# A change to a kernel

A Trainium2 kernel in Tile for eight cores. Each change is traced through the code before it is run; then its result is given, and at the end why.

## The inputs

From the reference program:

~~~python
D_MODEL = 1024
BATCH = 1
SEQ = 512
DEPTH = 1
DEC_BATCH = 1
DEC_SEQ = 256
PAST_LEN = 128
GRID_W = 64
EPS = 1e-6
POOL_WIDTH = D_MODEL // 2
POOL_WINDOWS = (2, 4, 8, 16)
POOL_GROUPS = len(POOL_WINDOWS)
POOL_GROUP_DIM = POOL_WIDTH // POOL_GROUPS
HEAD_DIM = 64
N_Q_HEADS = 8
N_KV_HEADS = 2
GQA_GROUP = N_Q_HEADS // N_KV_HEADS
ATTN_WIDTH = N_Q_HEADS * HEAD_DIM
KV_WIDTH = N_KV_HEADS * HEAD_DIM
MIX_WIDTH = POOL_WIDTH + ATTN_WIDTH
IN_WIDTH = POOL_WIDTH + ATTN_WIDTH + 2 * KV_WIDTH
ROPE_HALF = HEAD_DIM // 2
ROPE_THETA = 10000.0
ATTN_SCALE = 1.0 / math.sqrt(HEAD_DIM)
Q_BLOCK = 128
PEER_HEADS = 8
PEER_NKEYS = 128
PEER_EXPERTS = PEER_NKEYS * PEER_NKEYS
PEER_KEY_DIM = 256
PEER_HALF = PEER_KEY_DIM // 2
PEER_TOPK = 16
PEER_CHUNK = 128
kernel_name = "hymba_pool_gqa_peer_encoder"
_drawn_inputs = setup_float32
def setup_float32(seed: int = 0) -> dict:
    key = jax.random.key(0)
    ks = jax.random.split(key, 15)
    f32 = jnp.float32
    nrm = lambda k, shape, s: jax.random.normal(k, shape, f32) * s
    return {
        "x_prompt": nrm(ks[0], (BATCH, SEQ, D_MODEL), 1.0),
        "x_sample": nrm(ks[1], (DEC_BATCH, DEC_SEQ, D_MODEL), 1.0),
        "norm1_g": 1.0 + nrm(ks[2], (DEPTH, D_MODEL), 0.02),
        "w_in": nrm(ks[3], (DEPTH, D_MODEL, IN_WIDTH), D_MODEL ** -0.5),
        "pool_w": nrm(ks[4], (DEPTH, POOL_GROUPS, POOL_GROUP_DIM, POOL_GROUP_DIM), POOL_GROUP_DIM ** -0.5),
        "pool_scale": 1.0 + nrm(ks[5], (DEPTH, POOL_WIDTH), 0.02),
        "q_norm_g": 1.0 + nrm(ks[6], (DEPTH, HEAD_DIM), 0.02),
        "k_norm_g": 1.0 + nrm(ks[7], (DEPTH, HEAD_DIM), 0.02),
        "w_out": nrm(ks[8], (DEPTH, MIX_WIDTH, D_MODEL), MIX_WIDTH ** -0.5),
        "norm2_g": 1.0 + nrm(ks[9], (DEPTH, D_MODEL), 0.02),
        "peer_wq": nrm(ks[10], (DEPTH, D_MODEL, PEER_HEADS * PEER_KEY_DIM), D_MODEL ** -0.5),
        "peer_subkeys": nrm(ks[11], (DEPTH, PEER_HEADS, 2, PEER_NKEYS, PEER_HALF), PEER_HALF ** -0.5),
        "peer_u": nrm(ks[12], (DEPTH, PEER_EXPERTS, D_MODEL), D_MODEL ** -0.5),
        "peer_v": nrm(ks[13], (DEPTH, PEER_EXPERTS, D_MODEL), PEER_HEADS ** -0.5),
    }
def setup_float32(seed=0):
    import zlib
    import numpy as np
    out = dict(_drawn_inputs(seed))
    spreads = {}
    factors = {'norm1_g': 2.779, 'pool_scale': 8.216, 'q_norm_g': 8.0, 'k_norm_g': 8.0, 'norm2_g': 21.362}
    for name, (base, spread) in spreads.items():
        noise = np.random.default_rng([zlib.crc32(name.encode()), seed]).standard_normal(out[name].shape)
        drawn = base * np.exp(spread * noise) if base else spread * noise
        out[name] = __import__('jax').numpy.asarray(drawn.astype(out[name].dtype))
    for name, factor in factors.items():
        out[name] = (out[name] * factor).astype(out[name].dtype)
    return out
def setup_inputs():
    return {k: jnp.asarray(v).astype(jnp.bfloat16) for k, v in setup_float32(0).items()}
~~~

## The kernel

This version passes the check below. Parts that the changes do not touch are left out, as marked.

~~~python
import numpy as np
from concourse import mybir, bass
F32 = mybir.dt.float32
F16 = mybir.dt.float16
BF16 = mybir.dt.bfloat16
I32 = mybir.dt.int32
ALU = mybir.AluOpType
ACTF = mybir.ActivationFunctionType
AX = mybir.AxisListType
GROUPS = [list(range(8))]
NC = 8
PP, SS = 64, 32
T = PP + SS
# ... lines 14 to 16 left out
NCAND = sum((a1 - a0) * n for a0, a1, n in STAIR)
# ... lines 18 to 25 left out
SORD = np.concatenate([np.arange(0, SS, 2), np.arange(1, SS, 2)])
def rope_tables():
    inv = 1.0 / (10000.0 ** (np.arange(0, 32, 2, dtype=np.float32) / 32))
    tab = np.zeros((NC, T, 128), np.float32)
    for c in range(NC):
        pos = np.concatenate([PP * c + np.arange(PP), SS * c + SORD])
        row, col = (pos // 64).astype(np.float32), (pos % 64).astype(np.float32)
# ... lines 33 to 37 left out
def band_tables():
    tab = np.zeros((NC, 128, 4, T), np.float32)
    for c in range(NC):
        for n, own, base_row, halo_row, col0 in ((512, PP, 0, T, 0), (256, SS, PP, T + 16, PP)):
            start = own * c
            order = np.arange(own) if own == PP else SORD
# ... lines 44 to 57 left out
def bc(ap, shape, axis):
    return ap.unsqueeze(axis).to_broadcast(shape)
def kernel(tc, ins, outs):
    nc = tc.nc
    v, s, g, pe, sp = nc.vector, nc.scalar, nc.gpsimd, nc.tensor, nc.sync
# ... lines 63 to 65 left out
    xp, xs_in = ins["x_prompt"], ins["x_sample"]
# ... lines 67 to 69 left out
    with ExitStack() as es:
        cp = es.enter_context(tc.sbuf_pool(name="const", bufs=1))
        big = es.enter_context(tc.sbuf_pool(name="big", bufs=1))
        pa = es.enter_context(tc.psum_pool(name="psA", bufs=2))
        pb = es.enter_context(tc.psum_pool(name="psB", bufs=4))
        kvP_all = big.tile([128, 2, NC, PP], F16, name="kvP_all")
        kvS_all = big.tile([128, 2, NC, SS], F16, name="kvS_all")
        xnP_all = big.tile([128, NC, 8, PP], F16, name="xnP_all")
        xnS_all = big.tile([128, NC, 8, SS], F16, name="xnS_all")
        sel = big.tile([128, 3, T], F16, name="sel")
        G_all = [big.tile([128, NC, 256], F16, name=f"G_all{j}") for j in range(6)]
        rcv = [big.tile([128, NC, 128], F16, name=f"rcv{j}") for j in range(6)]
        xnP_f, xnS_f = (t[:].rearrange("p r k t -> p (r k t)").bitcast(BF16) for t in (xnP_all, xnS_all))
        fin_all = [(xnP_f if j < 4 else xnS_f)[:, 1024 * (j % 4):1024 * (j % 4) + 1024].rearrange("p (r c) -> p r c", r=NC)
                   for j in range(6)]
        shared = [kvP_all, kvS_all, xnP_all, xnS_all, sel] + G_all + rcv
        cc = es.enter_context(tc.collective(replica_groups=GROUPS, sems=5 + 20, shared_outs=[t[:] for t in shared]))
        es.enter_context(tc.manual_schedule())
        sems = iter(cc.sems)
        def send(dst_ap, src_ap, **pat):
            sem = next(sems)
            n = cc.remote_dma_broadcast_einops(dst_ap, src_ap, remote_sem=sem, **pat)
            return lambda: cc.wait_inc(sem, n, acquire=[dst_ap])
        s.preload_act_table_set("natural_log_exp_and_others")
        id16t = cp.tile([128, 128], F16, name="id16t")
# ... lines 95 to 100 stand in the diff
        xh = cp.tile([32, 1024], BF16, name="xh")
        s.dma_start(out=xh[0:8, :], in_=xp[0, bass.ds(left * PP + PP - 8, 8), :])
        s.dma_start(out=xh[8:16, :], in_=xp[0, bass.ds(right * PP, 8), :])
# ... lines 104 to 118 stand in the diff
            sp.dma_start(out=wA[:, 4 * i:4 * i + 4, 0:512], in_=wi_r[:, 4 * i:4 * i + 4, 0:512])
        qkg = cp.tile([T, 2, 64], BF16, name="qkg")
        def load_g(i, nm, n):
            g.dma_start(out=grow[i][0:n, :], in_=ins[nm][0, :].rearrange("(k p) -> k p", p=128))
        load_g(0, "norm1_g", 8)
        g.dma_start(out=qkg[:, 1, :], in_=ins["k_norm_g"][0, :].partition_broadcast(T))
        g.dma_start(out=qkg[:, 0, :], in_=ins["q_norm_g"][0, :].partition_broadcast(T))
        pid = g.partition_id()
        band = cp.tile([128, 4, T], F16, name="band")
        g.dma_start(out=band[:], in_=band_d[bass.ds(pid, 1), :, :, :].rearrange("o p w f -> (o p) w f"))
        load_g(2, "pool_scale", 4)
        load_g(1, "norm2_g", 8)
        pw = cp.tile([128, 4, 128], BF16, name="pw")
        g.dma_start(out=pw[:], in_=pool_w[0].rearrange("g i o -> i g o"))
        u_r = u[0].rearrange("(a p) d -> p a d", p=128)
        uR = []
        for j in range(6):
            f = G_all[j][:].rearrange("p r f -> p (r f)").bitcast(BF16)
            uR += [f[:, 0:1024], f[:, 1024:2048]]
        uR += [rcv[j][:].rearrange("p r f -> p (r f)").bitcast(BF16) for j in range(4)]
        def load_u(eng, i):
            if i < 6:
                f = G_all[i][:].rearrange("p r f -> p (r f)").bitcast(BF16).rearrange("p (a d) -> p a d", a=2)
                eng.dma_start(out=f, in_=u_r[:, 2 * i:2 * i + 2, :])
            else:
                for a in (2 * i, 2 * i + 1):
                    eng.dma_start(out=uR[a], in_=u_r[:, a, :])
        wB = big.tile([128, 8, 1024], BF16, name="wB", tag="wB")
# ... lines 147 to 149 left out
        eps = cp.tile([128, 1], F32, name="eps")
        v.memset(eps[:], EPS)
        ln64 = cp.tile([128, 1], F32, name="ln64")
        v.memset(ln64[:], -4.1588830833596715)
        ones = cp.tile([128, 128], BF16, name="ones")
        v.memset(ones[:], 1.0)
        idb = cp.tile([128, 128], BF16, name="idb")
        idf = cp.tile([128, 128], F32, name="idf")
        iota8 = cp.tile([128, 128, 8], F16, name="iota8")
        iotai = cp.tile([128, 4, 128], I32, name="iotai")
        uT = [big.tile([128, 8, 128], BF16, name=f"uT{a}") for a in range(16)]
        skT = big.tile([128, 2, 128], BF16, name="skT")
        half = [0]
        def fill(eng, n=1):
            for _ in range(n):
                a, h = divmod(half[0], 2)
                if a == 16:
                    return
                pt = pb.tile([128, 4, 128], BF16, name="ptu", tag="b")
                for k in range(4):
                    pe.transpose(pt[:, k, :], uR[a][:, (4 * h + k) * 128:(4 * h + k + 1) * 128], idb[:])
                (s.copy if eng is s else v.tensor_copy)(uT[a][:, 4 * h:4 * h + 4], pt[:])
                half[0] += 1
        wsrc = cp.tile([128, 512], BF16, name="wsrc")
        v.memset(wsrc[:], 0.0)
        def warm(n):
            pt = pb.tile([128, 512], F32, name="warm", tag="b")
            for _ in range(n):
                pe.matmul(pt[:], wsrc[:, 0:128], wsrc[:], start=True, stop=True)
        warm(8)
        x1s = cp.tile([128, T, 8], F32, name="x1s")
        xnTP = cp.tile([128, 8, PP], F16, name="xnTP")
        xnTS = cp.tile([128, 8, SS], F16, name="xnTS")
        kvT = [cp.tile([128, 2, n], F16, name=f"kvT{n}") for n in (PP, SS)]
        with tc.sbuf_pool(name="mixer", bufs=1) as mp:
            v.tensor_copy(idb[:], id16)
            def gain(i, n):
                pg = pb.tile([128, n], BF16, name="pg", tag="b")
                pe.transpose(pg[:], grow[i][0:n, :], idb[0:n, 0:n])
                gT = cp.tile([128, n], F32, name=f"gT{i}")
                v.tensor_copy(gT[:], pg[:])
                return gT[:]
            g1 = gain(0, 8)
            hT = []
            for i in (0, 1):
                xT = pb.tile([128, 4, T], F32, name="xT", tag="b")
                for k in range(4):
                    pe.matmul(xT[:, k, :], x[0:T, (4 * i + k) * 128:(4 * i + k + 1) * 128], id16[0:T, 0:T], start=True, stop=True)
                h = mp.tile([128, 4, 128], F16, name=f"hT{i}")
                v.tensor_tensor(h[:, :, 0:T], xT[:], bc(g1[:, 4 * i:4 * i + 4], [128, 4, T], 2), ALU.mult)
                hT.append(h)
            junk = mp.tile([128, 1024], BF16, name="junk")
            ss1 = mp.tile([T, 1], F32, name="ss1")
            s.activation(junk[0:T, :], x[0:T, :], ACTF.Square, accum_out=ss1[:])
            L1 = mp.tile([T, 1], F32, name="L1")
            s.activation(L1[:], ss1[:], ACTF.Ln, scale=1.0 / 1024, bias=eps[0:T, :])
            rsq = mp.tile([T, 1], F32, name="rsq")
            s.activation(rsq[:], L1[:], ACTF.Exp, scale=-1.0, bias=ln64[0:T, :])
            rs1 = mp.tile([T, 1], F32, name="rs1")
            s.activation(rs1[:], L1[:], ACTF.Exp, scale=-0.5)
            lrs = mp.tile([T, 1], F32, name="lrs")
            v.tensor_scalar(lrs[:], L1[:], -0.5, None, ALU.mult)
            tabs = [mp.tile([T, 2, 64], F32, name=f"tabs{i}") for i in (0, 1)]
            def make_tabs(i, sc):
                v.scalar_tensor_tensor(tabs[i][:, 0, :], rope[:, 0:64], sc, qkg[:, i, :], ALU.mult, ALU.mult)
                for b in (0, 1):
                    f = lambda ap, bb: ap.rearrange("p (c b f) -> p c b f", c=2, b=2)[:, :, bb, :]
                    v.scalar_tensor_tensor(f(tabs[i][:, 1, :], b), f(rope[:, 64:128], b), sc, f(qkg[:, i, :], 1 - b),
                                           ALU.mult, ALU.mult)
            make_tabs(1, 1.0)
            make_tabs(0, 0.125)
# ... lines 221 to 226 stand in the diff
            for i in (0, 1):
                v.tensor_tensor(hT[i][:, :, T:128], xhT[:, 4 * i:4 * i + 4], bc(g1[:, 4 * i:4 * i + 4], [128, 4, 32], 2), ALU.mult)
            ssh = mp.tile([128, 1], F32, name="ssh")
            rs0 = mp.tile([128, 1], F32, name="rs0")
            s.copy(rs0[0:T, :], rs1[:])
            s.activation(junk[T:128, :], xh[:], ACTF.Square, accum_out=ssh[T:128, :])
            def rope_parts(z, nh, ti, nm, between=None):
                t1 = mp.tile([T, nh, 64], F32, name="t1" + nm)
                t2 = mp.tile([T, nh, 64], F32, name="t2" + nm)
                for b in (0, 1):
                    f = lambda ap, bb: ap.rearrange("p (h c b f) -> p h c b f", c=2, b=2, f=16)[:, :, :, bb, :]
                    sn = f(tabs[ti][:, 1, :], b).to_broadcast([T, nh, 2, 16])
                    v.tensor_tensor(f(t2[:].rearrange("p h d -> p (h d)"), b), f(z, 1 - b), sn, ALU.mult)
                if between:
                    between()
                v.tensor_tensor(t1[:], z.rearrange("p (h d) -> p h d", d=64),
                                bc(tabs[ti][:, 0, :], [T, nh, 64], 1), ALU.mult)
                v.tensor_tensor(t1[:], t1[:], t2[:], ALU.add)
                return t1
            def head_scale(ss, nh, nm):
                rr = mp.tile([T, nh], F32, name="rr" + nm)
                s.activation(rr[:], ss, ACTF.Ln, scale=rsq[:], bias=eps[0:T, :])
                s.activation(rr[:], rr[:], ACTF.Exp, scale=-0.5, bias=lrs[:])
                return rr
            kv16 = mp.tile([T, 2, 128], F16, name="kv16")
            ssk = mp.tile([T, 2], F32, name="ssk")
            for h in (0, 1):
                s.activation(junk[0:T, 0:64], zK[:, 64 * h:64 * h + 64], ACTF.Square, accum_out=ssk[:, h:h + 1])
            s.activation(kv16[:, 1, :], zK[:, 128:256], ACTF.Copy, scale=rs1[:])
            rrk = head_scale(ssk[:], 2, "k")
            s.activation(rs0[T:128, :], ssh[T:128, :], ACTF.Ln, scale=1.0 / 1024, bias=eps[T:128, :])
            s.activation(rs0[T:128, :], rs0[T:128, :], ACTF.Exp, scale=-0.5)
            tk = rope_parts(zK[:, 0:128], 2, 1, "k")
            v.tensor_tensor(kv16[:, 0, :].rearrange("p (h d) -> p h d", h=2), tk[:], bc(rrk[:], [T, 2, 64], 2), ALU.mult)
            zQ = [pb.tile([T, 256], F32, name=f"zQ{hh}", tag="b") for hh in (0, 1)]
            ptk = pb.tile([128, 2, T], F16, name="ptk", tag="b")
            for k in range(8):
                if k == 6:
                    for i in (0, 1):
                        pe.transpose(ptk[:, i, :], kv16[:, i, :], id16[0:T, 0:T])
# ... lines 267 to 282 stand in the diff
            warm(2)
            qTp = [mp.tile([128, 2, PP], F16, name=f"qTp{hh}") for hh in (0, 1)]
            qTs = mp.tile([128, 4, SS], F16, name="qTs")
            ssq = [mp.tile([T, 4], F32, name=f"ssq{hh}") for hh in (0, 1)]
            q16 = [mp.tile([T, 2, 2, 64], F16, name=f"q16{hh}") for hh in (0, 1)]
            sqq = [mp.tile([T, 4, 64], F32, name=f"sqq{hh}") for hh in (0, 1)]
            for hh in (0, 1):
                s.activation(sqq[hh][:], zQ[hh][:].rearrange("p (h d) -> p h d", d=64), ACTF.Square)
# ... lines 291 to 345 stand in the diff
            pps = [None] * 6
            def transp(i):
                pps[i] = pb.tile([128, nblk[i], 128], F32, name="ptp", tag="b")
                for b in range(nblk[i]):
# ... lines 350 to 445 stand in the diff
        for i in range(2):
            sp.dma_start(out=vA[:, 5 * i:5 * i + 5, :], in_=v_r[:, 5 * i:5 * i + 5, :])
        vB = big.tile([128, 6, 1024], BF16, name="vB", tag="wB")
# ... lines 449 to 456 stand in the diff
        v.tensor_copy(skT[:], pts[:])
        v.tensor_copy(idf[:], id16)
        ownsum = cp.tile([128, 16], F16, name="ownsum")
        ownf = cp.tile([128, 16], F32, name="ownf")
        v.tensor_reduce(ownf[:], id16.rearrange("p (r q) -> p q r", r=NC), AX.X, ALU.add)
        v.tensor_copy(ownsum[:], ownf[:])
        rp = es.enter_context(tc.sbuf_pool(name="route", bufs=1))
        hidg = rp.tile([128, 16, 768], F16, name="hidg")
        qT2 = [rp.tile([128, 2, n * NC], F16, name=f"qT2{n}") for n in (PP, SS)]
        def head_q(dst, src, n):
            for hf in (0, 1):
                ps = pb.tile([128, n], F32, name="qps", tag="b")
                for k in range(8):
                    pe.matmul(ps[:], wqt[:, k, hf * 128:(hf + 1) * 128], src[:, :, k, :], start=k == 0, stop=k == 7)
                (v.tensor_copy if hf else s.copy)(dst[:, hf, :], ps[:])
        sE = rp.tile([128, 6, 2, 128], I32, name="sE")
        sv = rp.tile([128, 6, 2, 16], F32, name="sv")
        def top(tl, src):
            ps = pb.tile([128, 2, 2, 128], F32, name="sps", tag="b")
            for jj, t in enumerate(tl):
                for hf in (0, 1):
                    pe.matmul(ps[:, jj, hf, :], src[:, hf, (t % 4) * 128:(t % 4) * 128 + 128], skT[:, hf, :], start=True, stop=True)
            v.scalar_tensor_tensor(sE[:, tl[0]:tl[0] + 2].rearrange("p a c b -> p (a c b)"),
                                   ps[:].bitcast(I32).rearrange("p a c b -> p (a c b)"), -128,
                                   iotai[:].rearrange("p a b -> p (a b)"), ALU.bitwise_and, ALU.bitwise_or)
            rows = [(sE[:, t, hf, :].bitcast(F32), sv[:, t, hf, :]) for t in tl for hf in (0, 1)]
            tmp = [rp.tile([128, 128], F32, name="tmp", tag="tmp", bufs=4) for _ in rows]
            for row, o in rows:
                v.max(out=o[:, 0:8], in_=row)
            for (row, o), t in zip(rows, tmp):
# ... lines 487 to 497 stand in the diff
        def route_a():
            svi = sv[:].bitcast(I32)
            c1 = rp.tile([128, 6, 16], I32, name="c1")
            c2 = rp.tile([128, 6, 16], I32, name="c2")
            v.tensor_scalar(c1[:], svi[:, :, 0, :], 127, 7, ALU.bitwise_and, ALU.logical_shift_left)
            v.tensor_scalar(c2[:], svi[:, :, 1, :], 127, None, ALU.bitwise_and)
            mx = rp.tile([128, 6, 1], F32, name="mx")
            v.tensor_scalar(mx[:], sv[:, :, 0, 0:1], 1.0 / 64, None, ALU.add)
            d1 = rp.tile([128, 6, 16], F32, name="d1")
            d2 = rp.tile([128, 6, 16], F32, name="d2")
            v.tensor_tensor(d1[:], sv[:, :, 0, :], mx[:].to_broadcast([128, 6, 16]), ALU.subtract)
            v.tensor_tensor(d2[:], sv[:, :, 1, :], sv[:, :, 1, 0:1].to_broadcast([128, 6, 16]), ALU.subtract)
            cand = rp.tile([128, 6, NCAND], F32, name="cand")
            code = rp.tile([128, 6, NCAND], I32, name="code")
            off = 0
            for a0, a1, nb in STAIR:
                na = a1 - a0
                shp = [128, 6, na, nb]
                for dst, p1, p2, op in ((cand, d1, d2, ALU.add), (code, c1, c2, ALU.bitwise_or)):
                    v.tensor_tensor(dst[:, :, off:off + na * nb].rearrange("p h (a b) -> p h a b", a=na),
                                    p1[:, :, a0:a1].unsqueeze(3).to_broadcast(shp),
# ... lines 519 to 535 left out
        def route_b(cv, cw):
            cvi = cv[:].bitcast(I32)
            th = rp.tile([128, 6, 16], F32, name="th")
            s.activation(th[:], cw[:], ACTF.Tanh, scale=0.5)
            v.tensor_scalar(cw[:], th[:], -1.0, 1.0, ALU.mult, ALU.add)
            v.reciprocal(cw[:], cw[:])
            v.scalar_tensor_tensor(cw[:].rearrange("p a b -> p (a b)"), th[:].rearrange("p a b -> p (a b)"), 1.0,
                                   cw[:].rearrange("p a b -> p (a b)"), ALU.add, ALU.mult)
# ... lines 544 to 546 left out
            sel_t = rp.tile([128, 6, 3, 16], F16, name="sel_t")
            v.tensor_copy(sel_t[:, :, 0:2, :].rearrange("p h i k -> p i h k"), ii[:])
            zs = rp.tile([128, 6, 1], F32, name="zs")
            v.tensor_reduce(zs[:], cw[:], AX.X, ALU.add)
            v.reciprocal(zs[:], zs[:])
            v.tensor_tensor(sel_t[:, :, 2, :], cw[:], zs[:].to_broadcast([128, 6, 16]), ALU.mult)
            return sel_t
        def route_c(sel_t):
            pts = pb.tile([48, 6, 128], F16, name="pts", tag="b")
            for i in range(6):
                pe.transpose(pts[:, i, :], sel_t[:, i].rearrange("p i k -> p (i k)"), id16)
            selT = rp.tile([48, NC, T], F16, name="selT")
            v.tensor_copy(selT[:, :, 0:PP], pts[:, 0:4, :].rearrange("p a (b t) -> p (a b) t", b=2))
            v.tensor_copy(selT[:, :, PP:T], pts[:, 4:6, :].rearrange("p a (b t) -> p (a b) t", b=4))
            return send(sel[:], selT[:].rearrange("p s t -> p (s t)"), rearrange="R (i k) (S t) -> S (R k) i t", sizes={"i": 3})
        gp = es.enter_context(tc.sbuf_pool(name="gates", bufs=2))
        x1g = cp.tile([128, 6, 128], F32, name="x1g")
        waits = [None] * 6
        def gate_batches():
            for j in range(6):
                gs = big.tile([128, 128, 16], F16, name="gs", tag="uraw", bufs=3)
                for hf in (0, 1):
                    t0 = 16 * j + 8 * hf
                    oo = (rp, big)[hf].tile([128, 2, 128, 8], F16, name="oo", tag=("sE", "wqt")[hf])
                    o1, o2 = oo[:, 0], oo[:, 1]
                    shp = [128, 128, 8]
                    v.tensor_tensor(o2, iota8[:], bc(sel[:, 1, t0:t0 + 8], shp, 1), ALU.is_equal)
                    v.tensor_tensor(o1, iota8[:], bc(sel[:, 0, t0:t0 + 8], shp, 1), ALU.is_equal)
                    v.tensor_tensor(o1, o1, bc(sel[:, 2, t0:t0 + 8], shp, 1), ALU.mult)
                    for q in (0, 1):
                        ps = pb.tile([128, 4, 128], F32, name="gps", tag="b")
                        for i in range(4):
                            pe.matmul(ps[:, i, :], o2[:, :, 4 * q + i], o1[:, :, 4 * q + i], start=True, stop=True)
                        t1 = 8 * hf + 4 * q
                        s.copy(gs[:, :, t1:t1 + 4].rearrange("p i t -> p t i"), ps[:])
                        if (hf, q) == (1, 1):
                            waits[j] = send(G_all[j][:], gs[:].rearrange("p i t -> p (i t)"), rearrange="R p (S e) -> S p R e")
                        yield
        gb = gate_batches()
        cands = route_a()
        for a in range(16):
            ps = pa.tile([128, 512], F32, name="hps", tag="a0")
# ... lines 589 to 608 stand in the diff
                for jj in (0, 1):
                    ps = pb.tile([128, 3, 128], F32, name="xgp", tag="b")
                    for j in range(3):
                        pe.transpose(ps[:, j, :], x1s[:, 16 * (3 * jj + j):16 * (3 * jj + j) + 16, :].rearrange("p t b -> p (t b)"), idf[:])
                    s.copy(x1g[:, 3 * jj:3 * jj + 3, :], ps[:])
        def product(j):
            waits[j]()
            at = big.tile([128, 16, NC, 16], F16, name="at", tag="uraw", bufs=3)
            o = 16 * j if j < 4 else 16 * (j - 4)
            hv = hidg[:, :, 0:512] if j < 4 else hidg[:, :, 512:768]
            hv = hv.rearrange("p a (r t) -> p a r t", r=NC)[:, :, :, o:o + 16]
            gv = G_all[j][:].rearrange("p r (a t) -> p a r t", a=16)
            v.tensor_tensor(at[:], hv, gv, ALU.mult)
            return at
        def finish(j):
            rwaits[j]()
            sm = gp.tile([128, 128], F32, name="sm", tag="sm")
            v.tensor_reduce(sm[:], rcv[j][:].rearrange("p r c -> p c r"), AX.X, ALU.add)
            fin = gp.tile([128, 128], BF16, name="fin", tag="fin")
            v.tensor_tensor(fin[:], sm[:], x1g[:, j, :], ALU.add)
            if j == 4:
                return send(fin_all[j], fin[:], repeat="R (q b) c -> S (R q) b c", sizes={"b": 8})
            return send(fin_all[j], fin[:], repeat="R p c -> S p R c")
        def store(j, w):
            w()
            if j < 4:
                o = outs[0][0].rearrange("(r m) (b c) -> m b r c", r=NC, b=8)[16 * j:16 * j + 16]
                sp.dma_start(out=o.rearrange("m b r c -> (m b) r c"), in_=fin_all[j])
            else:
                o = outs[1][0].rearrange("(n e) c -> n e c", e=2)[:, j - 4, :]
                sp.dma_start(out=o, in_=fin_all[j].rearrange("p r c -> p (r c)"))
# ... lines 640 to 643 left out
        at = product(0)
        pend = None
        for j in range(6):
            stage = big.tile([128, 1024], F16, name="stage", tag=f"uT{j}")
            nxt = product(j + 1) if j < 5 else None
            for h in (0, 1):
                ps = pa.tile([128, 512], F32, name="opsum", tag=f"a{h}")
                for a in range(16):
                    pe.matmul(ps[:], at[:, a].rearrange("p r t -> p (r t)"),
# ... lines 653 to 657 left out
                if j < 5:
                    (v.tensor_copy if h else s.copy)(stage[:, h * 512:(h + 1) * 512], ps[:])
                    continue
                c = slice(h * 512, h * 512 + 512)
                s.copy(stage[:, h * 512:h * 512 + 256], ps[:, 0:256])
                v.tensor_copy(stage[:, h * 512 + 256:h * 512 + 512], ps[:, 256:512])
                lw.append(send(rcv5[:, h], stage[:, c], rearrange="R (S q) c -> S (R q) c"))
                pf = pb.tile([16, 512], F32, name="pf", tag="b")
                for i in range(4):
                    pe.matmul(pf[:, i * 128:(i + 1) * 128], x1s[:, 80:96, 4 * h + i], idf[:], start=i == 0, stop=False)
                pfs.append(pf)
            at = nxt
            if j < 5:
                rwaits[j] = send(rcv[j][:], stage[:], rearrange="R (S q) (b c) -> S (q b) R c", sizes={"b": 8})
        store(*pend)
        for h in (0, 1):
# ... lines 674 to 677 left out
            s.copy(fl[:, 0:256], pf[:, 0:256])
            v.tensor_copy(fl[:, 256:512], pf[:, 256:512])
            lw[h] = send(fin5[:, h], fl[:], repeat="R q c -> S (R q) c")
        for h in (0, 1):
            lw[h]()
            o = outs[1][0].rearrange("(n e) c -> n e c", e=2)[:, 1, h * 512:h * 512 + 512]
            sp.dma_start(out=o, in_=fin5[:, h])
~~~

## The check

Each version is built for the chip and then run in the instruction-level simulator with its race detector on. The run must end, and the outputs must be finite and agree with the reference within bounds. A version can fail by a data race, a semaphore race, a deadlock, NaN or inf, wrong values, a read of memory that it has not written, or a refusal by the build. The simulator fills memory that was never written with NaN and refuses most reads of bytes that still belong to an earlier tile. Tile gives a tile its slot at its first write; tiles of one tag take their slots in the order in which the code first writes them, while other ready work may be reordered; a deadlock over slots is found when the kernel is built. The race detector takes semaphore waits and drains, with what follows from them, as order. Queue order serves between TensorE's matmuls and transposes, except in the row-tile case below; on another engine it does not order a compute instruction's write after an earlier compute instruction's read, whatever the distance. It also counts as data races, when nothing orders them, two engines on one PSUM bank and 32-partition quadrant, reads included; two matmuls from different row tiles of one tiling mode into one bank and quadrant; and two Pool instructions in which different Q7 cores both read or both write the same 16 partitions, the cores being counted from each operand's start partition. A wait on an engine's compute instruction covers its earlier compute instructions. Most reads of SBUF or PSUM bytes last written under another tensor's name are refused, padding included.

## Change 1, to the kernel above

~~~diff
--- before.py
+++ after.py
@@ -95,6 +95,8 @@
         s.dma_start(out=id16t[:], in_=id16_d[:])
         id16 = id16t[:]
         pid = s.partition_id()
+        x = cp.tile([128, 1024], BF16, name="x")
+        s.dma_start(out=x[PP + 16:T, :], in_=xs_in[0].rearrange("(n e) d -> n e d", e=2)[bass.ds(pid * 16, 16), 1, :])
         rope = cp.tile([T, 128], F32, name="rope")
         s.dma_start(out=rope[:], in_=rope_d[bass.ds(pid, 1), :, :].rearrange("o p f -> (o p) f"))
         left, right = (pid + 7) % 8, (pid + 1) % 8
@@ -104,15 +106,14 @@
         s.dma_start(out=xh[16:24, :], in_=xs_in[0, bass.ds(left * SS + SS - 8, 8), :])
         s.dma_start(out=xh[24:32, :], in_=xs_in[0, bass.ds(right * SS, 8), :])
         grow = [cp.tile([8, 128], BF16, name=f"grow{i}") for i in range(3)]
-        x = cp.tile([128, 1024], BF16, name="x")
         pid = sp.partition_id()
         sp.dma_start(out=x[0:PP, :], in_=xp[0, bass.ds(pid * PP, PP), :])
-        for e in (0, 1):
-            sp.dma_start(out=x[PP + 16 * e:PP + 16 * e + 16, :],
-                         in_=xs_in[0].rearrange("(n e) d -> n e d", e=2)[bass.ds(pid * 16, 16), e, :])
+        xs_eo = xs_in[0].rearrange("(n e) d -> n e d", e=2)
+        sp.dma_start(out=x[PP:PP + 16, :], in_=xs_eo[bass.ds(pid * 16, 16), 0, :])
         wA = big.tile([128, 8, 1280], BF16, name="wA", tag="wA")
         wi_r = w_in[0].rearrange("(k p) n -> p k n", p=128)
-        sp.dma_start(out=wA[:, :, 1024:1280], in_=wi_r[:, :, 1024:1280])
+        for i in range(2):
+            sp.dma_start(out=wA[:, 4 * i:4 * i + 4, 1024:1280], in_=wi_r[:, 4 * i:4 * i + 4, 1024:1280])
         for i in range(4):
             sp.dma_start(out=wA[:, 2 * i:2 * i + 2, 512:1024], in_=wi_r[:, 2 * i:2 * i + 2, 512:1024])
         for i in range(2):
@@ -221,6 +222,7 @@
             xhT = pb.tile([128, 8, 32], F32, name="xhT", tag="b")
             for k in range(8):
                 pe.matmul(xhT[:, k, :], xh[:, k * 128:(k + 1) * 128], id16[0:32, 0:32], start=True, stop=True)
+            warm(5)
             zK = pb.tile([T, 256], F32, name="zK", tag="b")
             for k in range(8):
                 pe.matmul(zK[:], hT[k // 4][:, k % 4, 0:T], wA[:, k, 1024:1280], start=k == 0, stop=k == 7)
@@ -267,16 +269,16 @@
                 rhs = wA[:, k, 512:1024].rearrange("p (k hh n) -> p hh k n", k=2, hh=2)
                 for hh in (0, 1):
                     pe.matmul(zQ[hh][:], hT[k // 4][:, k % 4, 0:T], rhs[:, hh], start=k == 0, stop=k == 7)
+            v.tensor_copy(kvT[1][:], ptk[:, :, PP:T])
             v.tensor_copy(kvT[0][:], ptk[:, :, 0:PP])
-            v.tensor_copy(kvT[1][:], ptk[:, :, PP:T])
-            v.memset(uR[0][0:1, 0:1], 0.0)
-            wait_kv = [send(dst[:], kt[:], repeat="R p c t -> S p c R t") for dst, kt in zip((kvP_all, kvS_all), kvT)]
-            load_u(sp, 0)
+            v.memset(wB[0:1, 0, 0:1], 0.0)
+            wait_kvS, wait_kvP = [send(dst[:], kt[:], repeat="R p c t -> S p c R t")
+                                  for dst, kt in ((kvS_all, kvT[1]), (kvP_all, kvT[0]))]
             for i in range(2):
                 sp.dma_start(out=wB[:, 4 * i:4 * i + 4, :], in_=wo_r[:, 4 * i:4 * i + 4, :])
             sp.dma_start(out=wqt[:], in_=wq[0].rearrange("(k p) n -> p k n", p=128))
             sp.dma_start(out=skR[:], in_=sk[0, 0].rearrange("p k e -> k p e"))
-            for i in (1, 2, 3, 4):
+            for i in range(6):
                 load_u(sp, i)
             g.iota(iotai[:], pattern=[[0, 4], [1, 128]], base=0, channel_multiplier=0)
             g.iota(iota8[:], pattern=[[1, 128], [0, 8]], base=0, channel_multiplier=0, allow_small_or_imprecise_dtypes=True)
@@ -291,55 +293,71 @@
             zP = pb.tile([128, 512], F32, name="zP", tag="b")
             for k in range(8):
                 pe.matmul(zP[:], hT[k // 4][:, k % 4, :], wA[:, k, 0:512], start=k == 0, stop=k == 7)
-            ptv = pa.tile([128, 6, 128], F16, name="ptv", tag="a0")
-            V2 = mp.tile([128, 6, 2, 2, 64], F16, name="V2")
-            ptv_r = ptv[:].rearrange("p b (k d) -> p b k d", k=2)
-            for w in wait_kv:
-                w()
+            warm(2)
             for hh in (0, 1):
                 tq = rope_parts(zQ[hh][:], 4, 0, f"q{hh}", lambda: v.tensor_reduce(ssq[hh][:], sqq[hh][:], AX.X, ALU.add))
                 rrq = head_scale(ssq[hh][:], 4, f"q{hh}")
-                if hh == 0:
-                    for b in range(4):
-                        pe.transpose(ptv[:, b, :], kvP_all[:, 1, 2 * b:2 * b + 2, :].rearrange("p r t -> p (r t)"), id16)
-                    for b in range(2):
-                        pe.transpose(ptv[:, 4 + b, :], kvS_all[:, 1, 4 * b:4 * b + 4, :].rearrange("p r t -> p (r t)"), id16)
                 v.tensor_tensor(q16[hh][:].rearrange("p j k d -> p k j d"), tq[:].rearrange("p (k j) d -> p k j d", k=2),
                                 bc(rrq[:].rearrange("p (k j) -> p k j", k=2), [T, 2, 2, 64], 3), ALU.mult)
-            zp16 = mp.tile([128, 512], F16, name="zp16")
-            for hh in (0, 1):
+            def q_transpose(hh):
                 ptq = pb.tile([128, 2, T], F16, name="ptq", tag="b")
                 for j in range(2):
                     pe.transpose(ptq[:, j, :], q16[hh][:, j].rearrange("p k d -> p (k d)"), id16[0:T, 0:T])
-                eng = v.tensor_copy if hh else s.copy
-                eng(qTp[hh][:], ptq[:, :, 0:PP])
-                eng(qTs[:, 2 * hh:2 * hh + 2, :], ptq[:, :, PP:T])
-                if hh == 0:
-                    s.activation(zp16[:], zP[:], ACTF.Copy, scale=rs0[:])
-                    s.copy(V2[:, :, :, 0, :], ptv_r)
-                    s.copy(V2[:, :, :, 1, :], ptv_r)
-                    warm(2)
-            g2, psc = gain(1, 8), gain(2, 4)
+                s.copy(qTs[:, 2 * hh:2 * hh + 2, :], ptq[:, :, PP:T])
+                s.copy(qTp[hh][:], ptq[:, :, 0:PP])
+            zp16 = mp.tile([128, 512], F16, name="zp16")
+            s.activation(zp16[:], zP[:], ACTF.Copy, scale=rs0[:])
+            dps = pb.tile([128, 4, T], F32, name="dps", tag="b")
+            for w in range(4):
+                pe.matmul(dps[:, w, :], zp16[:, w * 128:(w + 1) * 128], band[:, w, :], start=True, stop=True)
+            q_transpose(0)
+            dT = mp.tile([128, 4, T], F16, name="dT")
+            s.copy(dT[:], dps[:])
+            wait_kvS()
+            ptvS = pb.tile([128, 2, 128], F16, name="ptvS", tag="b")
+            for b in range(2):
+                pe.transpose(ptvS[:, b, :], kvS_all[:, 1, 4 * b:4 * b + 4, :].rearrange("p r t -> p (r t)"), id16)
+            wait_kvP()
+            ptvP = pb.tile([128, 4, 128], F16, name="ptvP", tag="b")
+            for b in range(4):
+                pe.transpose(ptvP[:, b, :], kvP_all[:, 1, 2 * b:2 * b + 2, :].rearrange("p r t -> p (r t)"), id16)
             S = [None] * 4
-            for j in (0, 1):
+            def score(j):
                 for kv in (0, 1):
                     r = slice(kv * 64, kv * 64 + 64)
                     ps = pa.tile([128, 512], F32, name="sp2", tag=f"a{kv}")
                     pe.matmul(ps[:], qTp[j][r].rearrange("p h t -> p (h t)"),
                               kvP_all[r, 0].rearrange("p r t -> p (r t)"), start=True, stop=True)
-                    S[2 * j + kv] = ps[:]
-            dps = pb.tile([128, 4, T], F32, name="dps", tag="b")
+                    S[2 * j + kv] = ps
+            score(0)
+            q_transpose(1)
+            V2S = mp.tile([128, 2, 2, 2, 64], F16, name="V2S")
+            V2P = mp.tile([128, 4, 2, 2, 64], F16, name="V2P")
+            def dup(V, pt, r):
+                s.copy(V[:, :, :, r, :], pt[:].rearrange("p b (k d) -> p b k d", k=2))
+            dup(V2S, ptvS, 0)
+            dup(V2S, ptvS, 1)
+            sS = pa.tile([128, 2, 256], F32, name="sS", tag="a0")
+            for kv in (0, 1):
+                r = slice(kv * 64, kv * 64 + 64)
+                pe.matmul(sS[:, kv, :], qTs[r].rearrange("p h t -> p (h t)"),
+                          kvS_all[r, 0].rearrange("p r t -> p (r t)"), start=True, stop=True)
+            g2, psc = gain(1, 8), gain(2, 4)
+            yps = pb.tile([128, 4, T], F32, name="yps", tag="b")
             for w in range(4):
-                pe.matmul(dps[:, w, :], zp16[:, w * 128:(w + 1) * 128], band[:, w, :], start=True, stop=True)
+                pe.matmul(yps[:, w, :], pw[:, w, :], dT[:, w, :], start=True, stop=True)
             nblk = [4, 4, 4, 4, 2, 2]
             p = [mp.tile([128, 128 * n], F16, name=f"p{i}") for i, n in enumerate(nblk)]
             PT = [mp.tile([128, n, 128], F16, name=f"PT{i}") for i, n in enumerate(nblk)]
-            nm = [mp.tile([128, 1], F32, name=f"nm{i}") for i in range(6)]
+            nm = [mp.tile([128, 1], F32, name=f"nm{i}") for i in range(4)]
             l = [mp.tile([128, 1], F32, name=f"l{i}") for i in range(6)]
             dg = [mp.tile([128, 128], F16, name=f"dg{i}") for i in range(6)]
-            def smax(i):
-                v.tensor_reduce(nm[i][:], S[i], AX.X, ALU.max, negate=True)
-                s.activation(p[i][:], S[i], ACTF.Exp, bias=nm[i][:], accum_out=l[i][:])
+            nmS = mp.tile([128, 2], F32, name="nmS")
+            def vmax(i):
+                v.tensor_reduce(nm[i][:], S[i][:], AX.X, ALU.max, negate=True)
+            def exp(i):
+                src, b = (S[i][:], nm[i][:]) if i < 4 else (sS[:, i - 4, :], nmS[:, i - 4:i - 3])
+                s.activation(p[i][:], src, ACTF.Exp, bias=b, accum_out=l[i][:])
             def diag(i):
                 v.reciprocal(l[i][:], l[i][:])
                 v.tensor_scalar(dg[i][:], id16, l[i][:], None, ALU.mult)
@@ -350,96 +368,113 @@
                     pe.matmul(pps[i][:, b, :], p[i][:, b * 128:(b + 1) * 128], dg[i][:], start=True, stop=True)
             def evac(i, eng):
                 (s.copy if eng is s else v.tensor_copy)(PT[i][:], pps[i][:])
-            def early(k0, k1):
-                for db in range(8):
-                    for k in range(k0, k1):
-                        pe.matmul(x1T[db // 4][:, db % 4, 0:T], wB[:, k, db * 128:(db + 1) * 128], mixP[:, k, :], start=False, stop=False)
-            smax(0)
-            smax(1)
-            smax(2)
+            def residual(t, cols, db0):
+                for d in range(t.shape[1]):
+                    pe.matmul(t[:, d, :], x[0:T, (db0 + d) * 128:(db0 + d + 1) * 128], id16[0:T, cols], start=d == 0, stop=False)
+                for d in range(t.shape[1]):
+                    for k in range(4):
+                        pe.matmul(t[:, d, :], wB[:, k, (db0 + d) * 128:(db0 + d + 1) * 128], mixP[:, k, cols], start=False, stop=False)
+            def attend(t, mx, db0):
+                n = t.shape[1]
+                for d in range(n):
+                    for k in range(4):
+                        pe.matmul(t[:, d, :], wB[:, 4 + k, (db0 + d) * 128:(db0 + d + 1) * 128], mx[:, k, :],
+                                  start=False, stop=k == 3 and d == n - 1)
+            def norm2(t, cols, db0):
+                n, c = t.shape[1], t.shape[2]
+                sq = mp.tile([128, n, c], BF16, name=f"sq{c}{db0}")
+                s.activation(sq[:], t[:], ACTF.Square)
+                xg = mp.tile([128, n, c], F32, name=f"xg{c}{db0}")
+                v.tensor_tensor(xg[:], t[:], bc(g2[:, db0:db0 + n], [128, n, c], 2), ALU.mult)
+                return sq, xg
+            def scale2(c, sqs):
+                ss = pb.tile([128, c], F32, name="ss2", tag="b")
+                sl = [sq[:, d, :] for sq in sqs for d in range(sq.shape[1])]
+                for d in range(8):
+                    pe.matmul(ss[:], ones[:], sl[d], start=d == 0, stop=d == 7)
+                rs2 = mp.tile([128, c], F32, name=f"rs2{c}")
+                s.activation(rs2[:], ss[:], ACTF.Ln, scale=1.0 / 1024, bias=eps[:])
+                s.activation(rs2[:], rs2[:], ACTF.Exp, scale=-0.5)
+                return rs2
+            cS, cP = slice(PP, T), slice(0, PP)
+            vmax(0)
+            v.tensor_reduce(nmS[:], sS[:], AX.X, ALU.max, negate=True)
+            exp(4)
+            exp(5)
+            vmax(1)
+            exp(0)
+            diag(4)
+            diag(5)
+            transp(4)
+            transp(5)
+            score(1)
+            exp(1)
+            mixP = mp.tile([128, 4, T], F16, name="mixP")
+            v.tensor_tensor(mixP[:], yps[:], bc(psc, [128, 4, T], 2), ALU.mult)
+            evac(4, v)
+            evac(5, s)
+            x1S = pa.tile([128, 8, SS], F32, name="x1S", tag="a1")
+            residual(x1S, cS, 0)
+            opsS = pb.tile([128, 2, 2, 2, 32], F32, name="opsS", tag="b")
+            for kv in (0, 1):
+                for b in range(2):
+                    pe.matmul(opsS[:, kv].rearrange("p a h t -> p (a h t)"), V2S[:, b, kv].rearrange("p r d -> p (r d)"),
+                              PT[4 + kv][:, b, :], start=b == 0, stop=b == 1)
+            mixS = mp.tile([128, 4, SS], F16, name="mixS")
+            for h in (0, 1):
+                r = slice(h * 64, h * 64 + 64)
+                (s.copy if h else v.tensor_copy)(mixS[r].rearrange("p (k a) t -> p k a t", k=2), opsS[r, :, :, h, :])
             diag(0)
             transp(0)
-            smax(3)
-            dT = mp.tile([128, 4, T], F16, name="dT")
-            s.copy(dT[:], dps[:])
+            vmax(2)
+            exp(2)
+            attend(x1S, mixS, 0)
             diag(1)
             transp(1)
-            for kv in (0, 1):
-                r = slice(kv * 64, kv * 64 + 64)
-                ps = pa.tile([128, 256], F32, name="sp3", tag=f"a{kv}")
-                pe.matmul(ps[:], qTs[r].rearrange("p h t -> p (h t)"),
-                          kvS_all[r, 0].rearrange("p r t -> p (r t)"), start=True, stop=True)
-                S.append(ps[:])
             evac(0, v)
-            yps = pb.tile([128, 4, T], F32, name="yps", tag="b")
-            for w in range(4):
-                pe.matmul(yps[:, w, :], pw[:, w, :], dT[:, w, :], start=True, stop=True)
-            smax(4)
+            sqS, xgS = norm2(x1S, cS, 0)
+            rs2S = scale2(SS, [sqS])
+            v.tensor_tensor(xnTS[:], xgS[:], bc(rs2S[:], [128, 8, SS], 1), ALU.mult)
+            wait_S = send(xnS_all[:], xnTS[:], repeat="R p k t -> S p R k t")
+            vmax(3)
+            exp(3)
+            evac(1, v)
+            dup(V2P, ptvP, 0)
+            dup(V2P, ptvP, 1)
             diag(2)
             transp(2)
-            evac(1, s)
-            smax(5)
-            mixP = mp.tile([128, 4, T], F16, name="mixP")
-            v.tensor_tensor(mixP[:], yps[:], bc(psc, [128, 4, T], 2), ALU.mult)
-            x1T = [pa.tile([128, 4, 128], F32, name=f"x1T{i}", tag=f"a{i}") for i in (0, 1)]
-            for db in range(8):
-                pe.matmul(x1T[db // 4][:, db % 4, 0:T], x[0:T, db * 128:(db + 1) * 128], id16[0:T, 0:T], start=db % 4 == 0, stop=False)
             diag(3)
             transp(3)
             evac(2, v)
-            diag(4)
             evac(3, s)
-            transp(4)
-            early(0, 2)
-            diag(5)
-            transp(5)
-            evac(4, v)
-            evac(5, s)
-            early(2, 4)
-            ops = pb.tile([128, 4, 2, 64], F32, name="ops", tag="b")
+            s.copy(x1s[:, PP:T, :].rearrange("p t b -> p b t"), x1S[:])
+            x1P = [pa.tile([128, 4, PP], F32, name=f"x1P{i}", tag=f"a{i}") for i in (0, 1)]
+            for i in (0, 1):
+                residual(x1P[i], cP, 4 * i)
+            opsP = pb.tile([128, 4, 2, 64], F32, name="opsP", tag="b")
             for i, (j, kv) in enumerate(((0, 0), (0, 1), (1, 0), (1, 1))):
                 for b in range(4):
-                    pe.matmul(ops[:, 2 * kv + j].rearrange("p h t -> p (h t)"), V2[:, b, kv].rearrange("p r d -> p (r d)"),
+                    pe.matmul(opsP[:, 2 * kv + j].rearrange("p h t -> p (h t)"), V2P[:, b, kv].rearrange("p r d -> p (r d)"),
                               PT[i][:, b, :], start=b == 0, stop=b == 3)
-            mixA = mp.tile([128, 4, T], F16, name="mixA")
+            mixA = mp.tile([128, 4, PP], F16, name="mixA")
             for h in (0, 1):
                 r = slice(h * 64, h * 64 + 64)
-                (s.copy if h else v.tensor_copy)(mixA[r, :, 0:PP], ops[r, :, h, :])
-            ops2 = pb.tile([128, 2, 2, 2, 32], F32, name="ops2", tag="b")
-            for kv in (0, 1):
-                for b in range(2):
-                    pe.matmul(ops2[:, kv].rearrange("p a h t -> p (a h t)"), V2[:, 4 + b, kv].rearrange("p r d -> p (r d)"),
-                              PT[4 + kv][:, b, :], start=b == 0, stop=b == 1)
-            for h in (0, 1):
-                r = slice(h * 64, h * 64 + 64)
-                (s.copy if h else v.tensor_copy)(
-                    mixA[r, :, PP:T].rearrange("p (k a) t -> p k a t", k=2), ops2[r, :, :, h, :])
-            sqx = [mp.tile([128, 4, T], BF16, name=f"sqx{i}") for i in (0, 1)]
-            xg = [mp.tile([128, 4, T], F32, name=f"xg{i}") for i in (0, 1)]
-            ss2 = pb.tile([128, T], F32, name="ss2", tag="b")
-            for dh in (0, 1):
-                for db in range(4):
-                    for k in range(4):
-                        pe.matmul(x1T[dh][:, db, 0:T], wB[:, 4 + k, (4 * dh + db) * 128:(4 * dh + db + 1) * 128], mixA[:, k, :],
-                                  start=False, stop=k == 3 and db == 3)
-                s.activation(sqx[dh][:], x1T[dh][:, :, 0:T], ACTF.Square)
-                v.tensor_tensor(xg[dh][:], x1T[dh][:, :, 0:T], bc(g2[:, 4 * dh:4 * dh + 4], [128, 4, T], 2), ALU.mult)
-            for db in range(8):
-                pe.matmul(ss2[:], ones[:], sqx[db // 4][:, db % 4, :], start=db == 0, stop=db == 7)
-            rs2 = mp.tile([128, T], F32, name="rs2")
-            s.activation(rs2[:], ss2[:], ACTF.Ln, scale=1.0 / 1024, bias=eps[:])
-            s.activation(rs2[:], rs2[:], ACTF.Exp, scale=-0.5)
-            for dst, t0, t1 in ((xnTS, PP, T), (xnTP, 0, PP)):
-                for dh in (0, 1):
-                    v.tensor_tensor(dst[:, 4 * dh:4 * dh + 4, :], xg[dh][:, :, t0:t1], bc(rs2[:, t0:t1], [128, 4, t1 - t0], 1), ALU.mult)
-                if t0:
-                    wait_S = send(xnS_all[:], xnTS[:], repeat="R p k t -> S p R k t")
-                else:
-                    wait_P = send(xnP_all[:], xnTP[:], repeat="R p k t -> S p R k t")
+                (s.copy if h else v.tensor_copy)(mixA[r], opsP[r, :, h, :])
+            fill(v)
+            fill(s)
+            n2 = []
             for i in (0, 1):
-                s.copy(x1s[:, :, 4 * i:4 * i + 4].rearrange("p t b -> p b t"), x1T[i][:, :, 0:T])
-        v.memset(uR[10][0:1, 0:1], 0.0)
-        for i in range(5, 8):
+                attend(x1P[i], mixA, 4 * i)
+                n2.append(norm2(x1P[i], cP, 4 * i))
+            fill(v)
+            rs2P = scale2(PP, [n2[0][0], n2[1][0]])
+            for i in (0, 1):
+                v.tensor_tensor(xnTP[:, 4 * i:4 * i + 4, :], n2[i][1][:], bc(rs2P[:], [128, 4, PP], 1), ALU.mult)
+            wait_P = send(xnP_all[:], xnTP[:], repeat="R p k t -> S p R k t")
+            for i in (0, 1):
+                s.copy(x1s[:, 0:PP, 4 * i:4 * i + 4].rearrange("p t b -> p b t"), x1P[i][:])
+        v.memset(uR[12][0:1, 0:1], 0.0)
+        for i in range(6, 8):
             load_u(sp, i)
         v_r = vv[0].rearrange("(a p) d -> p a d", p=128)
         vA = big.tile([128, 10, 1024], BF16, name="vA", tag="wA")
@@ -449,8 +484,6 @@
         sp.dma_start(out=vB[:], in_=v_r[:, 10:16, :])
         def vblk(a):
             return vA[:, a, :] if a < 10 else vB[:, a - 10, :]
-        for i in range(8):
-            fill(s if i % 2 else v)
         pts = pb.tile([128, 2, 128], BF16, name="skp", tag="b")
         for i in range(2):
             pe.transpose(pts[:, i, :], skR[:, i, :], idb[:])
@@ -487,11 +520,25 @@
                 v.match_replace(out=t[:], in_to_replace=o[:, 0:8], in_values=row, imm_value=-3.0e38)
             for (row, o), t in zip(rows, tmp):
                 v.max(out=o[:, 8:16], in_=t[:])
+        hS = {}
+        def hid_S(a, ps):
+            for k in range(8):
+                pe.matmul(ps, uT[a][:, k, :], xnS_all[:, :, k, :], start=k == 0, stop=k == 7)
         wait_S()
         head_q(qT2[1], xnS_all, 256)
-        fill(s, 2)
+        fill(v)
+        fill(s)
+        for i in (0, 1):
+            ps = pa.tile([128, 2, 256], F32, name="hps2", tag=f"a{i}")
+            for a in (0, 1):
+                hid_S(2 * i + a, ps[:, a, :])
+                fill(v)
+                fill(s)
+            hS[i] = ps
         top((4, 5), qT2[1])
         wait_P()
+        for i in (0, 1):
+            s.activation(hidg[:, 2 * i:2 * i + 2, 512:768], hS[i][:], ACTF.Gelu)
         head_q(qT2[0], xnP_all, 512)
         top((0, 1), qT2[0])
         top((2, 3), qT2[0])
@@ -589,20 +636,20 @@
             for k in range(8):
                 pe.matmul(ps[:], uT[a][:, k, :], xnP_all[:, :, k, :], start=k == 0, stop=k == 7)
             s.activation(hidg[:, a, 0:512], ps[:], ACTF.Gelu)
-            if a == 3:
+            if a == 4:
                 sel_t = route_b(*cands)
-            elif a == 4:
+            elif a == 5:
                 route_c(sel_t)()
-            elif a >= 6:
+            elif a >= 7:
                 next(gb)
             fill(s, 2)
-            ps = pa.tile([128, 256], F32, name="hps", tag="a1")
-            for k in range(8):
-                pe.matmul(ps[:], uT[a][:, k, :], xnS_all[:, :, k, :], start=k == 0, stop=k == 7)
-            s.activation(hidg[:, a, 512:768], ps[:], ACTF.Gelu)
-            if a >= 6:
+            if a >= 4:
+                ps = pa.tile([128, 256], F32, name="hps", tag="a1")
+                hid_S(a, ps[:])
+                s.activation(hidg[:, a, 512:768], ps[:], ACTF.Gelu)
+            if a >= 7:
                 next(gb)
-            if a >= 12:
+            if a >= 10:
                 next(gb)
             fill(s, 2)
             if a == 2:
~~~

### Trace

1. Hunks, in the diff's order.
 - Hunk 1: `x` is created earlier, and rows 80 to 95 of it are loaded from the Activation queue.
 - Hunk 2: `x` rows 0 to 63 and 64 to 79 stay on the SP queue. The last 256 columns of `wA` arrive in two DMAs.
 - Hunk 3: `warm(5)` is added before `zK` (tag b).
 - Hunk 4: the `kvT` copies are reordered, a memset of `wB[0:1, 0, 0:1]` replaces the `uR[0]` one, the kvS send goes first, and `load_u` 0 to 5 follow the weights.
 - Hunks 5 and 6: attention is split into S and P halves, with new PSUM tiles `ptvS`, `ptvP`, `sS` (tag a0), `opsS`, `x1S` (a1), `x1P` and `opsP`. Three fills move into the mixer, and the memset moves to `uR[12]`.
 - Hunk 7: eight fills are removed.
 - Hunk 8: hidden S products for a = 0 to 3 move ahead of routing, into `hps2` (a0, a1).
 - Hunk 9: the thresholds for `route_b`, `route_c` and `next(gb)` change.

2. Are all rows of `x` written before use? SP writes 0:64 and 64:80, and ACT writes 80:96 from `bass.ds(pid * 16, 16), 1`. The three ranges are disjoint and cover 0:T. The readers take `x[0:T, ...]`, and Tile makes them wait on all three DMAs. `x` is allocated once. This closes.

3. The two `wA` loads cover k 0:4 and 4:8 of columns 1024:1280, the same bytes as before. `warm(5)` takes a tag-b slot and has no reader. At `zK`, `xhT` is live, and the `xT` tiles were read earlier by the `hT` products. There is room.

4. Do the sends still pair with their waits? The unpacked list is `(kvS_all, kvT[1]), (kvP_all, kvT[0])`, assigned to `wait_kvS, wait_kvP` in that order. Each send takes its own semaphore from `sems`, in the same order on every core, and their number has not changed. `wait_kvS()` precedes the `ptvS` transposes, and `wait_kvP()` precedes `ptvP` and `score(0)`. The `sS` read of `kvS_all` comes after its wait too. The `wB` memset is followed by the DMA that overwrites that element. Closed.

5. Tag b holds four slots; where is it fullest? While `zP` is written, `zQ[0]`, `zQ[1]` and `zP` are live, and `warm(2)` takes the fourth. After the rope and `zp16` reads, all three are free. `dps` and `ptq` come and go. `ptvS` and `ptvP` stay live, and `q_transpose(1)` makes three. The two `dup(V2S, ...)` calls free `ptvS`. The two `pg` tiles of `gain` free themselves at once. Then `yps`, `pps[4]` and `pps[5]` beside `ptvP` make four. The next tag-b tile is `opsS`, written after `mixP` has read `yps` and after `evac(4, v)` and `evac(5, s)`. No cycle here.

6. Tags a0 and a1 hold two slots each. a0: `S[0]`, `sS`, then `S[2]` in `score(1)`. Before that, `exp(4)`, `exp(5)` and `exp(0)` have freed both earlier tiles. a1: `S[1]`, `S[3]`, then `x1S`, after `exp(1)` has freed `S[1]`. `x1P[0]` and `x1P[1]` come after `exp(2)` and `exp(3)`, and `x1S` has by then been copied into `x1s`. Slots do not deadlock.

7. What writes `sS`? The tile is `sS = pa.tile([128, 2, 256], F32, name="sS", tag="a0")`, so 2 × 256 × 4 = 2048 bytes per partition: exactly one bank. The loop runs twice.
 - kv = 0: r = 0:64, `pe.matmul(sS[:, 0, :], qTs[0:64] ..., kvS_all[0:64, 0] ..., start=True, stop=True)`. The contraction covers SBUF partitions 0 to 63, and the output is partitions 0 to 127 of columns 0 to 255.
 - kv = 1: r = 64:128. The contraction covers partitions 64 to 127, and the output is partitions 0 to 127 of columns 256 to 511, in the same bank.
 The operands' start partition sets the row position in the array (the Trainium skill, TensorE page). Both have K = 64 and output partitions 0 to 127, so one tiling mode is used at row positions 0 and 64.

8. Does anything order these two writes? They stand back to back on TensorE, with no reader of `sS` between them; `nmS`'s reduce and `exp(4)` come later. The Trainium skill's PSUM page says that different row tiles may not access one bank at the same time, that software has to synchronise them, and that such writes raise a collision or give wrong sums. Queue order does not serve across row tiles, and Tile gives two TensorE writes queue order only. Disjoint columns do not help, since the conflict is per bank and quadrant, and all four quadrants are shared. The removed code had two tiles, `pa.tile([128, 256], F32, name="sp3", tag=f"a{kv}")`, so the two row tiles wrote different banks. That separation is lost. This is a data race on every schedule.

9. Is the same pattern in the other new groups? `score` keeps `tag=f"a{kv}"`, one bank per row tile. `opsS`, `opsP`, `attend` and `hid_S` contract over 128 partitions. `residual` contracts over 96 partitions from 0 and then over 128, with no second row position. Only `sS` is exposed.

10. Accumulation bits: `residual` sets start only at d = 0, so later columns overwrite where bits are clear and then add. In `opsS`, kv = 1 restarts the bank after kv = 0 has finished, which clears bits and keeps data. In `hps2`, a = 1 starts after a = 0 has ended. Values hold.

11. Are fills ahead of their readers? Three run in the mixer and two before the S loop, so 5 halves stand before `hid_S(0)`, which needs 2. Then 7 for a = 1 (needs 4), 9 for a = 2 (6), 11 for a = 3 (8), and 13 at loop entry. Each a adds 4, so a = 4 finishes all 32. `route_c` at a = 5 sends `sel` after every `uR` read, so a peer's gates cannot land in `G_all` early. `uR[12]` is the first block of `load_u(6)`, which matches the moved memset.

12. Gate batches yield 6 × 2 × 2 = 24 times. The loop calls 9 × 2 for a ≥ 7 plus 6 for a ≥ 10, which is 24. `hidg` columns 512:768 are written for a = 0 to 3 by the two early Gelus and for a ≥ 4 in the loop. Complete.

13. Weighing: slots, semaphores, fills and gate counts all close, and nothing suggests a build refusal. The one fault is `sS`, where row tiles 0 and 64 write one bank and the same quadrants with nothing between them. It should be met at the second score matmul of the S half, and the race detector is expected to report it as a PSUM data race.

Verdict before the run: it fails with a data race (chance of passing: 4 in 100).

### Result

The version failed with a data race.

~~~text
concourse.bass_interp.WorkerRaceCondition: Worker process crashed during simulation: 1 (exit code 1), 2 (exit code 1), 4 (exit code 1), 5 (exit code 1), 6 (exit code 1), 7 (exit code 1), 8 (exit code 1)
Worker 1 raised bass_rust.PsumBankConflict: PSUM bank conflict (core 0): PE WRITE(sS_427) and the earlier PE WRITE(sS_427) both use PSUM bank 1, partitions 0-31, and nothing orders them: the earlier instruction is PE instruction #170 and engine PE is only synchronized with PE instructions through #168. PSUM collision: two Tensor Engine matmuls from different row tiles (stationary operands at SBUF partitions 0 and 64, tiling mode 64x128) write the same PSUM bank quadrant (partitions 0-127 and 0-127) without ordering. The PE array runs different row tiles of one tiling mode concurrently; on trn2 [cut]
Prior Instruction I-428 :  PE Matmult out=[dt.float32@sS_427_set:[[512, 128], [1, 256]]] in=[dt.float16@kvS_all_107_set:[[512, 64], [1, 256]], dt.float16@qTs_347_set:[[128, 64], [1, 128]]] start_tensor_calc=True stop_tensor_calc=True tile_size=(64, 128) tile_position=(0, 0) ldweights=False  layer=timed_kernel
Current Instruction I-429 :  PE Matmult out=[dt.float32@sS_427_set+256:[[512, 128], [1, 256]]] in=[dt.float16@kvS_all_107_set+32768:[[512, 64], [1, 256]], dt.float16@qTs_347_set+8192:[[128, 64], [1, 128]]] start_tensor_calc=True stop_tensor_calc=True tile_size=(64, 128) tile_position=(64, 0) ldweights=False  layer=timed_kernel
Prior Instruction Traceback:
File "kernel.py", line 343, in kernel
pe.matmul(sS[:, kv, :], qTs[r].rearrange("p h t -> p (h t)"),
Current Instruction Traceback:
File "kernel.py", line 343, in kernel
~~~

## Trying a fix

Steps 7 and 8 found this fault: I-428 and I-429 are the kv = 0 and kv = 1 writes of `sS`, tile positions (0, 0) and (64, 0), both in bank 1. Each needs its own bank; tags a0 and a1 supply them.

~~~diff
--- before.py
+++ after.py
@@ -338,8 +338,8 @@
             dup(V2S, ptvS, 0)
             dup(V2S, ptvS, 1)
-            sS = pa.tile([128, 2, 256], F32, name="sS", tag="a0")
+            sS = [pa.tile([128, 256], F32, name=f"sS{kv}", tag=f"a{kv}") for kv in (0, 1)]
             for kv in (0, 1):
                 r = slice(kv * 64, kv * 64 + 64)
-                pe.matmul(sS[:, kv, :], qTs[r].rearrange("p h t -> p (h t)"),
+                pe.matmul(sS[kv][:], qTs[r].rearrange("p h t -> p (h t)"),
                           kvS_all[r, 0].rearrange("p r t -> p (r t)"), start=True, stop=True)
             g2, psc = gain(1, 8), gain(2, 4)
@@ -357,5 +357,5 @@
                 v.tensor_reduce(nm[i][:], S[i][:], AX.X, ALU.max, negate=True)
             def exp(i):
-                src, b = (S[i][:], nm[i][:]) if i < 4 else (sS[:, i - 4, :], nmS[:, i - 4:i - 3])
+                src, b = (S[i][:], nm[i][:]) if i < 4 else (sS[i - 4][:], nmS[:, i - 4:i - 3])
                 s.activation(p[i][:], src, ACTF.Exp, bias=b, accum_out=l[i][:])
             def diag(i):
@@ -399,5 +399,6 @@
             cS, cP = slice(PP, T), slice(0, PP)
             vmax(0)
-            v.tensor_reduce(nmS[:], sS[:], AX.X, ALU.max, negate=True)
+            for kv in (0, 1):
+                v.tensor_reduce(nmS[:, kv:kv + 1], sS[kv][:], AX.X, ALU.max, negate=True)
             exp(4)
             exp(5)
~~~

Two live tiles never share a bank, so the row tiles part. Tag a1 now holds `S[1]` and the second `sS` tile; `exp(5)` frees the latter before `score(1)` writes `S[3]`, and `exp(1)` frees `S[1]` before `x1S`. Each tag keeps two slots and PSUM stays at eight banks. The maxima are the same. The remaining risk is a fault elsewhere in the rewritten mixer that the early stop hid. Chance of passing: 86 in 100.

The patched version passed the check.

The pass confirms that separate `sS` tiles cure the fault: the two row tiles no longer share a bank, and no order was added between them. It does not show how the patched version behaves on a chip, where it was not run. Given up are the single reduce over both halves and the free second slot of tag a1. Another mend would be to put a reader of the first half before the second matmul, which would lose their overlap.

## Why change 1 failed

The rule that decides is on the PSUM page of the Trainium skill: matmuls from different row tiles may not write one bank and quadrant at once, and software has to order them. Before the change each `kv` had its own tile through `tag=f"a{kv}"`, so no order was needed.

A chip would be harmed too: the page reports a measured error 1004 at four or more fp32 columns per matmul, and here each writes 256. This kernel on a chip: not run.

The trace in hindsight. Steps 7 and 8 decided it and hold: one 2048-byte bank, two row positions, and queue order that fails across row tiles. Recounted and agreeing: in step 11, 5, 7, 9 and 11 halves stand before a = 0 to 3, 13 at loop entry, and all 32 are done within a = 4; in step 12, 18 + 6 = 24 gate calls against 6 × 2 × 2 = 24. The patched version keeps the fill and gate counts, so its pass supports those closings. It also shows that the early stop hid no second fault that the check finds.

To carry over. When a change merges per-half matmul outputs into one PSUM tile, check whether the halves contract over different start partitions: different row tiles of one tiling mode that write the same quadrant need different banks, or an ordering between them, even in disjoint columns.
